# A change to a kernel

A Trainium2 kernel in raw Bass. Each change is traced through the code before it is run; then its result is given, and at the end why.

## The inputs

From the reference program:

~~~python
D_MODEL = 1024
BATCH = 1
SEQ = 256
DEPTH = 2
PLE_DIM = 256
ROPE_THETA = 500000.0
NORM_EPS = 1e-6
Q_BLOCK = 128
DA_HEADS = 4
DA_DQK = 64
DA_DV = 2 * DA_DQK
DA_ROT = DA_DQK // 4
SSD_HEADS = 8
SSD_HEADDIM = 64
SSD_DINNER = SSD_HEADS * SSD_HEADDIM
SSD_GROUPS = 2
SSD_DSTATE = 128
SSD_CONV = 4
SSD_CHUNK = 128
SSD_CONV_DIM = SSD_DINNER + 2 * SSD_GROUPS * SSD_DSTATE
GLA_HEADS = 4
GLA_DK = 64
GLA_DV = 128
GLA_GATE_RANK = 16
GLA_GATE_NORMALIZER = 16.0
GLA_CHUNK = 64
DA_WIDTH = DA_HEADS * DA_DV
GLA_WIDTH = GLA_HEADS * GLA_DV
MIX_WIDTH = DA_WIDTH + SSD_DINNER + GLA_WIDTH
D_FF = -(-8 * D_MODEL // (3 * 256)) * 256
IN_SIZES = (
    DA_HEADS * 2 * DA_DQK,
    DA_HEADS * 2 * DA_DQK,
    DA_WIDTH,
    SSD_DINNER,
    SSD_CONV_DIM,
    SSD_HEADS,
    GLA_HEADS * GLA_DK,
    GLA_HEADS * GLA_DK,
    GLA_WIDTH,
    GLA_WIDTH,
    GLA_GATE_RANK,
)
IN_COLS = sum(IN_SIZES)
IN_SPLITS = tuple(int(v) for v in np.cumsum(IN_SIZES)[:-1])
GRID_W = 64
def setup_inputs(seed=0):
    out = dict(first_inputs(seed))
    for name, value in second_inputs(seed + 1).items():
        if name != "x":
            out[name + "_2"] = value
    return out
def setup_inputs(seed=0):
    import zlib
    import numpy as np
    out = dict(_drawn_inputs(seed))
    spreads = {}
    factors = {'da_q_norm': 5.827,
     'da_k_norm': 5.687,
     'da_lambda_q1': 3.985,
     'da_lambda_k2': 3.571,
     'da_sub_norm': 5.723,
     'ssd_conv_b': 2.929,
     'ssd_norm': 4.286,
     'gla_b_gate': 8.0,
     'gla_norm': 7.376,
     'ffn_norm': 3.332,
     'mla_qa_norm_2': 28.653,
     'ada_b_2': 8.0,
     'norm_pre_2': 3.695,
     'norm_post_2': 7.349,
     'hg_o_norm_2': 8.0,
     'mla_kva_norm_2': 8.0}
    for name, (base, spread) in spreads.items():
        noise = np.random.default_rng([zlib.crc32(name.encode()), seed]).standard_normal(out[name].shape)
        drawn = base * np.exp(spread * noise) if base else spread * noise
        out[name] = __import__('jax').numpy.asarray(drawn.astype(out[name].dtype))
    for name, factor in factors.items():
        out[name] = (out[name] * factor).astype(out[name].dtype)
    return out
~~~

## The kernel

This version passes the check below. Parts that the changes do not touch are left out, as marked.

~~~python
import math
from contextlib import ExitStack
import numpy as np
import concourse.bass as bass
from concourse import mybir
P = 128
D = 1024
S = 256
CTX = 256
DEPTH = 2
EPS = 1e-6
NT = S // P
KC = D // P
PLE = 256
DA_H, DQK, DV = 4, 64, 128
# ... lines 16 to 24 left out
NH = DI // P
PE_D = 64
QR, KVR = D // 4, D // 8
MLA_SCALE = (128 + 64) ** -0.5
# ... lines 29 to 35 stand in the diff
    for name, n in CONST_COLS.items():
        where[name] = (at, at + n)
        at += n
    return where, at
def constants():
    where, width = const_slices()
    c = np.zeros((P, width), np.float32)
    def put(name, value):
        a, b = where[name]
        c[:, a:b] = value
    k, q = np.arange(P)[:, None], np.arange(P)[None, :]
    put("ident", k == q)
    put("upper", k <= q)
# ... lines 49 to 54 stand in the diff
    tok = np.arange(S)
    inv = np.float32(10000.0) ** (-np.arange(0, 32, 2, dtype=np.float32) / np.float32(32))
    ang = np.concatenate([(tok // 64).astype(np.float32)[:, None] * inv,
# ... lines 58 to 62 left out
    for lev in range(NLEV):
# ... lines 64 to 67 left out
class Turns:
# ... lines 69 to 74 left out
    def buf(self, name):
        p = self.at[name] % 2
        return self.area[:, p * 1024:(p + 1) * 1024]
    def wait_free(self, eng, name, i=0):
        k = self.at[name]
        eng.wait_ge(self.free[k % 2], i * (self.n // 2) + k // 2 + 1)
    def wait_filled(self, eng, name, i=0):
        eng.wait_ge(self.filled, i * self.n + (self.start + self.at[name] + 1))
    def wait_filled_before(self, eng, name, i=0):
        eng.wait_ge(self.filled, i * self.n + (self.start - self.n + self.at[name] + 1))
    def done(self, ins):
        ins.then_inc(self.filled, 1)
    def release(self, ins, name):
        ins.then_inc(self.free[self.at[name] % 2], 1)
class Ring:
# ... lines 90 to 97 left out
    def slot(self, name):
        return self.slots[:, self.at[name] % self.r, :]
    def wait_free(self, eng, name, i=0):
        k, f = self.at[name], len(self.free)
        eng.wait_ge(self.free[k % f], i * (self.n // f) + k // f + 1)
    def all_free(self, eng, i=0):
# ... lines 104 to 107 left out
    def wait_ready(self, eng, name, i=0):
# ... lines 109 to 111 left out
    def used(self, ins, name=None):
        ins.then_inc(self.free[self.at[name] % len(self.free) if name else 0], 1)
class Split:
    def __init__(self, high, low, high_ready, low_ready, free, pieces, turns, ends):
        self.high, self.low, self.high_ready, self.low_ready, self.free = high, low, high_ready, low_ready, free
        self.names = [n for n, _ in pieces]
        self.at = {n: k for k, n in enumerate(self.names)}
        self.by = dict(pieces)
        self.n, self.r = len(pieces), high.shape[1]
        assert self.n % self.r == 0
        self.turn = {n: sum(e == self.by[n] for _, e in pieces[:k + 1]) for k, (n, _) in enumerate(pieces)}
        self.per = {e: sum(e == x for _, x in pieces) for e in low_ready}
        self.turns, self.ends = turns, ends
        self.counted = [n for n in self.names if n not in ends]
        assert all(n in ends or n in self.counted[-self.r:] for n in self.names[-self.r:])
    def hi(self, name):
        return self.high[:, self.at[name] % self.r, :]
    def lo(self, name):
        return self.low[:, self.at[name] % self.r, :]
    def wait_free(self, eng, name, i=0):
        k = self.at[name] - self.r
        last = self.names[k]
        if last in self.ends:
            (self.turns.wait_filled if k >= 0 else self.turns.wait_filled_before)(eng, self.ends[last], i)
        else:
            eng.wait_ge(self.free, i * len(self.counted) + (self.counted.index(last) + 1 + (self.r if k >= 0 else self.r - len(self.counted))))
    def high_done(self, ins):
        ins.then_inc(self.high_ready, 1)
    def wait_high(self, eng, name, i=0):
        eng.wait_ge(self.high_ready, i * self.n + self.at[name] + 1)
    def low_done(self, ins, name):
        ins.then_inc(self.low_ready[self.by[name]], 1)
    def wait_low(self, eng, name, i=0):
        eng.wait_ge(self.low_ready[self.by[name]], i * self.per[self.by[name]] + self.turn[name])
    def used(self, ins, name):
        assert name in self.counted
        ins.then_inc(self.free, 1)
def program(nc, d, out):
    f32, f32r, i32 = mybir.dt.float32, mybir.dt.float32r, mybir.dt.int32
    ALU, ACT, AX = mybir.AluOpType, mybir.ActivationFunctionType, mybir.AxisListType
    V, A, T, G = nc.vector, nc.scalar, nc.tensor, nc.gpsimd
    ctx = ExitStack()
    with ctx:
        def sb(name, cols, dt=f32):
            return ctx.enter_context(nc.sbuf_tensor(name, [P, cols], dt))
        sems = {}
        def sem(name):
            if name not in sems:
                sems[name] = ctx.enter_context(nc.semaphore(name))
            return sems[name]
        where, n_const = const_slices()
        cst = sb("cst", n_const)
        C = {n: cst[:, a:b] for n, (a, b) in where.items()}
        ident, upper, ones = C["ident"], C["upper"], C["ones"]
# ... lines 166 to 177 stand in the diff
        def float32r_views(parts):
            cuts = {0, work.shape[1]}
# ... lines 180 to 191 left out
        pm = ctx.enter_context(nc.psum_tensor("pm", [P, 2048], f32))
# ... lines 193 to 195 left out
            def take(self, n):
                self.at += n
                assert self.at <= self.tile.shape[1], self.at
                return self.tile[:, self.at - n:self.at]
        bp = Bump(prm)
        p_qkg, p_lam, p_sub = bp.take(2 * DQK), bp.take(4 * DQK), bp.take(DV)
        p_ssdn, p_glan = bp.take(512), bp.take(GLA_V)
        p_dtb, p_alog, p_dskip = bp.take(8), bp.take(8), bp.take(8)
        p_attn, p_ffn = bp.take(KC), bp.take(KC)
        p_convw, p_convb, p_bgate = bp.take(32), bp.take(8), bp.take(2)
# ... lines 206 to 216 stand in the diff
        xn, aT = w.take(2048), w.take(2048)
        gu = w.take(FC * S)
# ... lines 219 to 221 left out
        dav = w.take(1024)
        sz_at = w.at
# ... lines 224 to 230 stand in the diff
        pT = w.take(NT * PLE)
# ... lines 232 to 237 stand in the diff
        qk_jt = qk.rearrange("p (t j n) -> p t j n", t=NT, j=2)
        pp, psig = mix[:, 0:2048], mix[:, 2048:3072]
# ... lines 240 to 264 left out
        class Event:
            def __init__(self, name, n=1, start=0):
                self.sem, self.n, self.start = sem(name), n, start
            def wait(self, eng, i, k=None):
                eng.wait_ge(self.sem, i * self.n + ((self.n if k is None else k) + self.start))
            def set(self, ins):
                ins.then_inc(self.sem, 1)
# ... lines 272 to 304 left out
        M = Turns(pm, sem("mixer_psum_filled"), [sem("mixer_psum_free0"), sem("mixer_psum_free1")],
                  ["norm0a", "norm0b", "small", "qT", "kT", "gate", "xsT", "score0", "bcum", "score1", "cumb0", "cumb1", "cb", "score2",
                   "state", "kendT", "mod0", "gla_att", "attT0", "modT0", "gla_st0", "gla_st1", "attT1", "pv", "mod1", "ydiag", "yoff", "modT1",
                   "mod2", "gla_out", "mix0", "modT2", "mod3", "mix1", "modT3", "mix2", "norm1a", "norm1b", "hT_a", "hT_b"])
# ... lines 309 to 336 left out
        cols = lambda name, i: d[name][i].rearrange("(c p) -> p c", p=P)
        def rows(name, i):
            return d[name][i].rearrange("(o n) -> o n", o=1).to_broadcast([P, d[name].shape[1]])
        TOK = CTX + S
        TT = TOK // P
        GH = 2
        NG = NH // GH
        J = GH * TT
# ... lines 345 to 347 left out
        oT = w2.take(NH * TOK)
# ... lines 349 to 352 left out
        running = (set0[:, 0:4096], ring[:, 3 * 4096:])
        decays = (set0[:, 4096:], raw[:, 8 * 1024:])
        QB, KF, KB, QF = range(4)
        DB, DF = range(2)
        array = lambda ap, k: ap[:, k * 1024:(k + 1) * 1024]
        k_both, z_in = raw3[:, 4, :], raw3[:, 5, :]
# ... lines 359 to 366 left out
        def halves_of(b, first, second, lev, at=0, width=1024):
            pair = running[b]
            h, base = 1 << lev, pair.offset + first * 1024 + at
            return bass.AP(pair.tensor, base, [list(pair.ap[0]), [2 * h, width // (2 * h)], [(second - first) * 1024 + h, 2], [1, h]])
        k_level = prm[:, 512:1536]
# ... lines 372 to 378 left out
        thousands = lambda ap: ap.rearrange("p (s n) -> p s n", n=1024)
        w3 = Bump(work)
# ... lines 381 to 386 left out
        vv = w3.take(TT * DI)
        vv3 = q3(vv, TT)
        qpe = w3.take(NT * NH * PE_D)
# ... lines 390 to 396 stand in the diff
        rt = vv[:, 6144:8192]
# ... lines 398 to 403 stand in the diff
        HG_ORDER = ("gf", "gb", "q", "v", "z")
        HG_PIECES = ("gf0", "gf1", "gb0", "gb1", "q0", "q1", "v0", "v1", "z0", "z1")
        pair_pieces = [f"{n}_{b}" for b in range(2) for n in HG_PIECES]
        HW = Ring(thousands(oT[:, 6 * 1024:]), [sem(f"hg_weights_ready{k}") for k in range(2)], [sem("hg_slot_free")], [(n, 1) for n in pair_pieces])
# ... lines 408 to 417 stand in the diff
        MGEMM = Turns(pg, sem("mla_gemm_filled"), [sem("mla_gemm_free0"), sem("mla_gemm_free1")],
                      ["y0a", "y0b", "y1a", "y1b", "qkv_c", "qkv_l"] + [f"z{k}" for k in range(4)]
                      + ["qn0", "qn1", "qp0", "qn2", "qn3", "qp1"] + [f"kn{k}" for k in range(8)] + [f"v{k}" for k in range(8)]
# ... lines 421 to 427 stand in the diff
        h_q, h_g, h_v, h_z = Event("hg_q_in"), Event("hg_gates_in", 2), Event("hg_v_in"), Event("hg_z_in")
        h_den, h_f, h_ks = Event("hg_denominators", 2), Event("hg_forget_gates"), Event("hg_k_summed")
# ... lines 430 to 435 stand in the diff
        m_qkv, m_qn, m_z = sem("qkv_in"), sem("latents_normed"), sem("mla_z_in")
        m_aT, m_kT = sem("qaT_in"), sem("kva_kpe_in")
        m_qp, m_qpr, m_qpT, m_kn, m_vv = sem("qpe_in"), sem("qpe_roped"), sem("qpeT_in"), sem("heads_in"), sem("mla_v_in")
        m_mx, m_p, m_pn, m_pT, m_o = sem("score_max"), sem("score_exp"), sem("probs_ready"), sem("probsT_in"), sem("mla_out")
        m_yfs, m_fin = sem("y_final_squares"), sem("out_ready")
# ... lines 441 to 450 stand in the diff
            sp.sem_inc(HS.free, HS.r)
            sp.sem_inc(HGEMM.filled, HGEMM.start)
# ... lines 453 to 456 left out
            GEMM.wait_filled(sp, "pleg1", DEPTH - 1)
            with sp.Fori(0, NG // 2) as n:
                for b in range(2):
                    for name in HG_PIECES:
                        which, half = hg_order[name[:-1]], int(name[-1])
                        HW.wait_free(sp, f"{name}_{b}", n)
                        sp.sem_inc(steps_apart, 1)
                        rows, cols_ = (slice(4 * half, 4 * half + 4), slice(0, 256)) if name[0] in "vz" else (slice(0, KC), slice(P * half, P * half + P))
                        dst = HW.slot(f"{name}_{b}").rearrange("p (c n) -> p c n", n=256 if name[0] in "vz" else P)
                        HW.loaded(sp.dma_start(dst, hg_w[which, n * 2 + b, :, rows, cols_]), f"{name}_{b}")
            HW.all_free(sp, NG // 2)
            HGEMM.wait_filled(sp, "z1", NG // 2 - 1)
            def piece(name, dst, src):
# ... lines 470 to 472 left out
            for n in range(2):
                if n == 1:
                    h_oT.wait(sp, NG - 1)
# ... lines 476 to 491 left out
            sp.dma_start(tok(out[0]), h3).then_inc(out_done, 16)
            sp.wait_ge(out_done, 16)
        def second_pool_early(pool):
            for i in range(DEPTH):
                pool.dma_start(p_pre[:, i * KC:(i + 1) * KC], cols("norm_pre_2", i)).then_inc(loaded_s2, 16)
                pool.dma_start(p_post[:, i * KC:(i + 1) * KC], cols("norm_post_2", i)).then_inc(loaded_s2, 16)
            pool.dma_start(p_qan, cols("mla_qa_norm_2", 0)).then_inc(loaded_s2, 16)
            pool.dma_start(p_kvan, cols("mla_kva_norm_2", 0)).then_inc(loaded_s2, 16)
        def second_pool(pool):
# ... lines 501 to 515 stand in the diff
            act.wait_ge(loaded_ctx, 16)
            for t in range(TT):
                src = xctx3[:, t, :] if t < NT else h3[:, t - NT, :]
# ... lines 519 to 521 left out
                if t == NT - 1:
                    act.wait_ge(e_h.sem, 3 * DEPTH + 1)
            def evac(n, b, name):
                dst, func, scale, event = dict(
                    q=(q_in(b), ACT.Silu, 1.0, h_q), v=(v_in(b), ACT.Copy, 1.0, h_v), z=(z_in, ACT.Silu, 1.0, h_z),
                    gf=(array(running[b], KF), ACT.Exp, -1.0, h_g), gb=(array(running[b], KB), ACT.Exp, -1.0, h_g))[name]
                HGEMM.wait_filled(act, f"{name}{b}", n)
                HGEMM.release(A.activation(dst, HGEMM.buf(f"{name}{b}"), func, scale=scale), f"{name}{b}")
                event.set(act.drain())
            def high(n, b, *names):
                for piece in names:
                    name = f"{piece}_{b}"
                    HW.wait_ready(act, name, n)
# ... lines 535 to 572 stand in the diff
                    HM.wait_filled(act, name, g)
                    HM.release(A.copy(hkendT[:, k * 768:(k + 1) * 768], HM.buf(name)[:, 0:768]), name)
                    h_keT.set(act.drain())
                if nxt:
# ... lines 577 to 604 stand in the diff
                MM.release(A.copy(gtb[:, s * D:(s + 1) * D], MM.buf(f"gt{s}")), f"gt{s}")
                act.drain().then_inc(m_gtb, 1)
# ... lines 607 to 628 left out
            MM.wait_filled(act, "gt2")
# ... lines 630 to 634 left out
            MM.wait_filled(act, "kvpe")
# ... lines 636 to 681 left out
        def second_pe(pe):
            def mm(out_, lhsT, rhs, first=True, last=True):
                return T.matmul(out_, lhsT, rhs, start=first, stop=last)
            def tr(out_, in_):
                return T.transpose(out_, in_, ident)
# ... lines 687 to 702 left out
            def project(n, b, unit):
                name, half = HG_ORDER[unit // 2], unit % 2
                pieces = [f"{name}{k}_{b}" for k in range(2)]
                if half == 0:
                    HGEMM.wait_free(pe, f"{name}{b}", n)
                o_ = HGEMM.buf(f"{name}{b}")
                if name in ("v", "z"):
                    if half == 0:
                        for p_ in pieces:
                            HS.wait_low(pe, p_, n)
                    wt = [tuple(x.rearrange("p (c n) -> p c n", n=256) for x in (HS.hi(p_), HS.lo(p_))) for p_ in pieces]
# ... lines 714 to 717 left out
                else:
                    HS.wait_low(pe, pieces[half], n)
                    wt = [x.rearrange("p (c n) -> p c n", n=P) for x in (HS.hi(pieces[half]), HS.lo(pieces[half]))]
                    for c in range(KC):
                        last = triple(o_[:, half * 512:(half + 1) * 512], [x[:, c, :] for x in wt], hT_split[c], c == 0, c == KC - 1)
                if half:
# ... lines 724 to 737 stand in the diff
                h_q.wait(pe, n * 2 + b)
                turns.wait_free(pe, "diag", turn)
                for j in range(J):
                    cs = slice(j * P, (j + 1) * P)
                    last = mm(turns.buf("diag")[:, cs], k_both[:, cs], q_in(b)[:, cs])
                turns.done(last)
            def out_head(n, hd, tiles=range(TT)):
# ... lines 745 to 751 left out
                wt = MW.slot(name).rearrange("p (c n) -> p c n", c=KC)
                for t in tiles:
                    y_ = f"y{n}{'ab'[t // 2]}"
                    last = mm(MGEMM.buf(y_)[:, (t % 2) * 512:(t % 2 + 1) * 512], oT3[:, hd, t * P:(t + 1) * P], wt[:, c, :], hd == 0, hd == NH - 1)
                    if hd == NH - 1 and t % 2:
                        MGEMM.done(last)
# ... lines 758 to 764 stand in the diff
                    if nxt:
                        for unit in units:
                            project(*nxt, unit)
                    else:
                        for _ in range(heads):
# ... lines 770 to 779 stand in the diff
                    HM.wait_free(pe, name, g)
                    for c, t in enumerate(tiles):
                        for a in range(GH):
# ... lines 783 to 789 stand in the diff
                    HM.wait_free(pe, name, g)
                    for c, t in enumerate(tiles):
                        for a in range(GH):
# ... lines 793 to 797 left out
                else:
                    HM.wait_free(pe, "diag", g)
# ... lines 800 to 803 left out
                HM.wait_free(pe, "o", g)
                for t in range(TT):
                    for a in range(GH):
                        o_ = HM.buf("o")[:, (t * GH + a) * P:(t * GH + a + 1) * P]
                        cs = slice((a * TT + t) * P, (a * TT + t + 1) * P)
                        parts = [(maps[:, cs], v4[:, t, a, :])]
                        if t > 0:
                            parts.append((array(running[b], QF)[:, cs], states5[:, t - 1, 0, a, :]))
                        if t != 1:
                            parts.append((array(running[b], QB)[:, cs], states5[:, {0: 0, 3: 1, 2: 2}[t], 1, a, :]))
# ... lines 814 to 835 stand in the diff
                MM.wait_free(pe, name)
                for c in range(2):
                    last = mm(MM.buf(name)[:, c * 512:(c + 1) * 512], ones, dg[:, c * 512:(c + 1) * 512])
                MM.done(last)
            h_oT.wait(pe, NG - 1)
# ... lines 841 to 849 left out
            wt = MW.slot("qkv")[:, 0:KC * 448].rearrange("p (c n) -> p c n", c=KC)
# ... lines 851 to 859 left out
            MW.used(pe.drain())
            pe.wait_ge(m_gt, 3)
            spread("gt2")
            for k in range(4):
# ... lines 864 to 866 left out
                wt = MW.slot(name).rearrange("p (c n) -> p c n", c=KC)
# ... lines 868 to 871 left out
                MW.used(pe.drain())
            pe.wait_ge(m_qn, 1)
            MM.wait_free(pe, "qaT")
# ... lines 875 to 878 left out
            MM.wait_free(pe, "kvpe")
# ... lines 880 to 957 left out
            for k in range(4):
# ... lines 959 to 968 left out
                MW.used(pe.drain())
        def second_dve(dve):
            dve.wait_ge(loaded_s2, 16 * (2 * DEPTH + 2))
# ... lines 972 to 981 left out
            def stream_norm(xc_, dst, sq, sig, streams=range(2)):
                for s in streams:
                    dve.wait_ge(sq, s + 1)
# ... lines 985 to 992 left out
            def stream_in(names, i, sig, split=False, streams=range(2)):
                for a in (2 * s_ + f_ for s_ in streams for f_ in range(2)):
# ... lines 995 to 997 left out
                    for c in range(4):
                        k, cs = 4 * f + c, slice(s * S, (s + 1) * S)
                        dst = hT_split[k][0][:, cs] if split else hT3[:, k, cs]
                        last = V.tensor_scalar(dst, MM.buf(name)[:, c * S:(c + 1) * S], g1[:, 2 * k + m_:2 * k + m_ + 1],
                                               mods4[:, i, k, m_:m_ + 1], ALU.mult, ALU.add)
                    if split:
# ... lines 1004 to 1009 left out
                        for c in range(4):
                            hi, lo = (x[:, s * S:(s + 1) * S] for x in hT_split[4 * f + c])
                            last = V.tensor_tensor(lo, y_[:, c * S:(c + 1) * S], hi.bitcast(f32), ALU.subtract)
                        dve.drain()
# ... lines 1014 to 1023 stand in the diff
            maps3 = q3(maps, J)
            j3 = lambda ap: q3(ap, J)
# ... lines 1026 to 1037 left out
            def queries_in(n, b):
# ... lines 1039 to 1041 left out
                h_ops.set(dve.drain())
# ... lines 1043 to 1051 left out
                V.tensor_tensor(dec[:, :, :, 0, 0], dec[:, :, :, 0, 0], dec[:, :, :, 1, 0], ALU.mult)
                dve.drain()
            def keep(lev, turns, name, turn):
# ... lines 1055 to 1076 stand in the diff
                    V.tensor_copy(states5[:, 0, k, :, :], src[:, 0])
                    dve.drain()
# ... lines 1079 to 1085 left out
                    HM.release(last, name)
                h_S.set(dve.drain())
# ... lines 1088 to 1124 stand in the diff
                dve.drain().then_inc(m_gt, 1)
            diag(ctx_lat[0], 1)
# ... lines 1127 to 1179 left out
                last = V.tensor_scalar(qaT[:, c * S:(c + 1) * S], MM.buf("qaT")[:, c * S:(c + 1) * S], p_qan[:, c:c + 1], None, ALU.mult)
# ... lines 1181 to 1235 left out
        def _(sp):
# ... lines 1237 to 1250 left out
            def layer_parameters(i):
# ... lines 1252 to 1265 left out
                for dst, src in small_loads:
                    sp.dma_start(dst, src).then_inc(loaded_prm, 16)
# ... lines 1268 to 1271 left out
            with sp.Fori(0, DEPTH) as i:
# ... lines 1273 to 1304 left out
                for k, name in enumerate(ple_pieces):
                    if k < 4:
                        piece(name, i, (lambda s: whole2(s[:, 0:512]), wp[:, :, 256 * k:256 * k + 256]))
                    else:
                        piece(name, i, (whole8, wpg[:, :, 256 * (k - 4):256 * (k - 4) + 256]))
            second_sp(sp)
# ... lines 1311 to 1316 stand in the diff
            with pool.Fori(0, DEPTH) as i:
                pool.dma_start(p_attn, cols("attn_norm", i)).then_inc(loaded_attn, 16)
# ... lines 1319 to 1338 left out
        def _(act):
# ... lines 1340 to 1343 left out
            A.activation(scc, scc, ACT.Silu).then_inc(silu_c, 1)
            act.wait_ge(loaded_h, 16)
            with act.Fori(0, DEPTH) as i:
                def squares(k, turn):
                    e_h.wait(act, i, turn)
# ... lines 1349 to 1358 left out
                def q_and_k():
# ... lines 1360 to 1365 left out
                    A.copy(kTz4[0:64, :, 0, :], kTb[0:64])
                    M.release(A.copy(kTz4[64:128, :, 1, :], kTb[64:128]), "kT")
# ... lines 1368 to 1374 stand in the diff
                    e_xs.set(A.activation(xc, xc, ACT.Silu))
                def gate_logs():
                    e_abs.wait(act, i)
                    A.activation(gax, gax, ACT.Exp, scale=-1.0)
                    A.activation(dtl, dtl, ACT.Exp, scale=-1.0)
                    A.activation(aneg, p_alog, ACT.Exp)
                    A.activation(lam[:, 2:4], lam[:, 0:2], ACT.Exp)
                    act.drain()
                    A.activation(gax, gax, ACT.Ln, bias=1.0)
                    A.activation(dtl, dtl, ACT.Ln, bias=1.0)
                    e_ln.set(act.drain())
# ... lines 1386 to 1478 left out
        def _(pe):
# ... lines 1480 to 1482 left out
            with pe.Fori(0, DEPTH) as i:
                def mm(out_, lhsT, rhs, first=True, last=True):
                    return T.matmul(out_, lhsT, rhs, start=first, stop=last)
                def tr(out_, in_):
                    return T.transpose(out_, in_, ident)
# ... lines 1488 to 1525 left out
                def columns_by_tokens(name, a_T, places, turn=None):
                    for hf in range(2):
                        wt = weights(f"{name}_{hf}", KC, 256)
# ... lines 1529 to 1540 left out
                def rows_to_width(turns, pieces, lhs):
# ... lines 1542 to 1544 left out
                    for name in pieces:
                        wt = weights(name, 2, D)
# ... lines 1547 to 1564 left out
                wt = weights("small", KC, 24)
# ... lines 1566 to 1576 left out
                def modulation(k):
                    M.wait_free(pe, f"mod{k}", i)
                    for a in range(3 * k, 3 * k + 3):
# ... lines 1580 to 1586 stand in the diff
                        W.used(last, f"ada{a}")
                def modulation_columns(k):
# ... lines 1589 to 1595 stand in the diff
                    keys = (t + 1) * P
                    for k, m_ in enumerate(maps):
# ... lines 1598 to 1767 left out
        def bc(ap, shape, *axes):
            for a in axes:
                ap = ap.unsqueeze(a)
            return ap.to_broadcast([P, *shape])
# ... lines 1772 to 1783 left out
        def group_rstd(dve, y, sq, groups, width, x=None):
# ... lines 1785 to 1797 left out
                V.tensor_scalar(ang[:, t * 8:t * 8 + 8], C["inv_freq"], posf[:, t:t + 1], None, ALU.mult)
# ... lines 1799 to 1822 left out
                def release(ins, name):
                    M.release(ins, name)
# ... lines 1825 to 2142 left out
~~~

## The check

Each version is built for the chip and then run in the instruction-level simulator with its race detector on. The run must end, and the outputs must be finite and agree with the reference within bounds. A version can fail by a data race, a semaphore race, a deadlock, NaN or inf, wrong values, a read of memory that it has not written, or a refusal by the build. The simulator fills memory that was never written with NaN and refuses most reads of bytes that still belong to an earlier tile.

## Change 1, to the kernel above

~~~diff
--- before.py
+++ after.py
@@ -29,7 +29,7 @@
 C_DAQ, C_DAK, C_DAV, C_Z, C_XBC, C_DT = 0, 512, 1024, 1536, 2048, 3072
 C_GQ, C_GV, C_GG, C_LR = 3080, 3592, 4104, 4616
 NLEV = 7
-CONST_COLS = dict(ident=128, upper=128, chunk_upper=128, causal=256, ones=128, inv_freq=8,
+CONST_COLS = dict(ident=128, upper=128, chunk_upper=128, causal=256, ones=128, inv_freq=8, streams=2,
                   ax_cos=NT * 32, ax_sin=NT * 32)
 def const_slices():
     at, where = 0, {}
@@ -49,6 +49,7 @@
     put("chunk_upper", (k <= q) & (k // 64 == q // 64))
     put("causal", np.concatenate([np.zeros((P, P)), np.where(q <= k, 0.0, -1e30)], axis=1))
     put("ones", 1.0)
+    put("streams", k % 32 == np.arange(2)[None, :])
     put("inv_freq", np.float32(500000.0) ** (-np.arange(0, ROT, 2, dtype=np.float32) / np.float32(ROT)))
     init = [0.8 - 0.6 * math.exp(-0.3 * i) for i in range(DEPTH)]
     lam = np.array([[[v, 1.0 - v]] * P for v in init], np.float32)
@@ -166,12 +167,12 @@
         h = sb("h", NT * D)
         h3 = h[:].rearrange("p (t n) -> p t n", t=NT)
         prm = sb("prm", 1712)
-        prm2 = sb("prm2", 340)
+        prm2 = sb("prm2", 340 + 30 * KC)
         posi = sb("posi", NT, i32)
         with nc.sbuf_tensor("ring", [P, 4 * 4096], f32) as ring:
             pass
         ring_r = sb("ring_r", 4 * 4096, f32r)
-        with nc.sbuf_tensor("work", [P, 31800], f32) as work:
+        with nc.sbuf_tensor("work", [P, 31536], f32) as work:
             pass
         start = lambda ap: ap.offset % work.shape[1]
         views = []
@@ -206,11 +207,11 @@
         p_wg2, p_li = bp.take(256), bp.take(2)
         convw3 = p_convw.rearrange("p (j c) -> p j c", j=4)
         b2 = Bump(prm2)
-        scc, p_adab, mods = b2.take(2 * KC), b2.take(24), b2.take(DEPTH * 48)
+        scc, p_adab, mods = b2.take(32 * KC), b2.take(24), b2.take(DEPTH * 48)
         p_pre, p_post, p_qan, p_kvan = b2.take(DEPTH * KC), b2.take(DEPTH * KC), b2.take(QR // P), b2.take(1)
         g1, gtp = b2.take(2 * KC), b2.take(2 * KC)
         st_a, st_b, st_c, st_m = b2.take(8), b2.take(8), b2.take(8), b2.take(8)
-        scc3 = scc.rearrange("p (c s) -> p c s", s=2)
+        scc3 = scc.rearrange("p (c s) -> p c s", s=32)
         mods4 = mods.rearrange("p (i c s) -> p i c s", i=DEPTH, s=2)
         q3 = lambda ap, a: ap.rearrange("p (a b) -> p a b", a=a)
         w = Bump(work)
@@ -224,7 +225,7 @@
         sz, sg, gqk, gv = (w.take(1024) for _ in range(4))
         xbc = w.take(8 * 259)
         xc, mix = w.take(2048), w.take(NT * MIX)
-        xde, st, bmT = w.take(512), w.take(512), w.take(256)
+        xde, st = w.take(512), w.take(512)
         gxa = w.take(1024)
         gx, gax, kendT = gxa[:, 0:512], gxa[:, 512:1024], gxa[:, 0:768]
         geb, gei, gqd, gqA, gqB, gkA, gkB = (w.take(512) for _ in range(7))
@@ -232,6 +233,7 @@
         kinvz, gatT, cbm, Sz = xn[:, 0:1024], xn[:, 1024:2048], aT[:, 0:512], aT[:, 512:2048]
         attn = qk[:, 0:1536]
         xh, xdt = xbc[:, 0:1024], xbc[:, 1024:2048]
+        bmT = gatT[:, 0:256]
         at1T, mod_rows = gqk, gqk[:, 0:768]
         ptok, junk = mix[:, 0:512], big
         gqA_to_gkB = work[:, w.at - 2560:w.at - 512]
@@ -390,7 +392,7 @@
         qpeT = w3.take(NH // 2 * S)
         kpeT2 = w3.take(2 * TOK)
         kvaT, qaT = w3.take(TOK), w3.take(2 * S)
-        gtb2 = w3.take(D)
+        gtb2 = prm[:, 512:512 + D]
         qkv = vv[:, 2048:2048 + 2 * 448]
         kvc = vv[:, 4096:4096 + 2 * 192]
         kpe = vv[:, 5120:5120 + TT * P]
@@ -398,6 +400,7 @@
         x3n, xctx_m = set0[:, 0:4096], vv[:, 0:2048]
         hq_tmp = qpeT
         n_a2, n_b2, n_c2 = p_lam[:, 0:8], p_lam[:, 8:16], p_lam[:, 16:24]
+        p_ogain = p_lam[:, 24:25]
         pr_ = qpe
         prT = work[:, 29696:29696 + 1024]
         y3 = knT[:, 0:2048]
@@ -408,10 +411,10 @@
         PAIR = [f"{n}{b}" for b in range(2) for n in HG_ORDER]
         HGEMM = Turns(pg, sem("hg_gemm_filled"), [sem("hg_gemm_free0"), sem("hg_gemm_free1")], PAIR, ahead=True)
         hg_last_of = {n: n[:-3] + n[-1] for n in pair_pieces if n[0] in "vz" or n[-3] == "1"}
-        HS = Split(thousands(ring_r[:, 0:4096]), thousands(ring_r[:, 4096:8192]), sem("hg_high_ready"), dict(pool=sem("hg_low_ready")),
-                   sem("hg_split_free"), [(n, "pool") for n in pair_pieces], HGEMM, hg_last_of)
+        HS = Split(thousands(ring_r[:, 0:4096]), thousands(ring_r[:, 4096:8192]), sem("hg_high_ready"), dict(dve=sem("hg_low_ready")),
+                   sem("hg_split_free"), [(n, "dve") for n in pair_pieces], HGEMM, hg_last_of)
         HM = Turns(pm, sem("hg_psum_filled"), [sem("hg_psum_free0"), sem("hg_psum_free1")],
-                   [f"lev{v}" for v in range(NLEV)] + ["keF", "keB", "stF", "stB", "diag", "o", "oT"])
+                   [f"lev{v}" for v in range(1, NLEV)] + ["keF", "keB", "stF", "stB", "diag", "o", "lev0", "oT"])
         m_pieces = ([(f"hgo{k}", 1) for k in range(4)] + [("qkv", 1)] + [(f"z{k}", 1) for k in range(4)]
                     + [("qb0", 1), ("qb1", 1), ("kvb", 1)] + [(f"mo{k}", 1) for k in range(4)])
         MW = Ring(ring3, [sem(f"mla_weights_ready{s}") for s in range(4)], [sem("mla_slot_free")], m_pieces)
@@ -421,7 +424,7 @@
                       + [f"s{k}" for k in range(NH)] + ["out_t0", "out_t1"])
         heads_order = [f"{n}{k}" for k in range(NH) for n in ("pT", "o")]
         MM = Turns(pm, sem("mla_psum_filled"), [sem("mla_psum_free0"), sem("mla_psum_free1")],
-                   ["h0", "h1", "h2", "h3", "diag", "gt0", "gt1", "n0", "n1", "n2", "n3", "gt2", "qaT", "kvpe", "qpeT0", "qpeT1"] + heads_order)
+                   ["h0", "h1", "h2", "h3", "diag", "lev0", "gt0", "gt1", "n0", "n1", "n2", "n3", "gt2", "qaT", "kvpe", "qpeT0", "qpeT1"] + heads_order + ["none"])
         all_turns = [HGEMM, HM, MGEMM, MM]
         loaded_s2, loaded_ctx, loaded_on, loaded_mask = sem("second_params_loaded"), sem("ctx_loaded"), sem("second_gains_loaded"), sem("masks_loaded")
         s2_sq, s2_xn, s2_hT, s2_g = sem("hg_squares"), sem("hg_rows_normed"), sem("hg_input_ready"), sem("hg_done")
@@ -430,6 +433,7 @@
         h_ops, h_klev = Event("hg_operands", NLEV), Event("hg_level_keys", NLEV)
         h_iops, h_keT = Event("hg_state_operands"), Event("hg_kendT_in", 2)
         h_S, h_map, h_og, h_oT = Event("hg_states"), Event("hg_maps"), Event("hg_out_normed"), Event("hg_oT_in")
+        h_oz, h_sq = Event("hg_out_gated"), Event("hg_out_squares")
         h_free = Event("hg_raw_used")
         m_gt, m_gtb, m_y, m_ysq = sem("post_gains"), sem("post_gains_in"), sem("y_in"), sem("y_squares")
         m_x, m_xn, m_hT, m_sq = sem("ctx_updated"), sem("mla_rows_normed"), sem("mla_input_ready"), sem("mla_squares")
@@ -441,10 +445,15 @@
         hg_w = d["hg_w_in_2"][0].rearrange("(c p) (k g n) -> k g p c n", p=P, k=5, g=NG)
         hg_order = {"q": 0, "v": 1, "gf": 2, "gb": 3, "z": 4}
         tok = lambda ap: ap.rearrange("(t p) n -> p t n", p=P)
-        def pairs_loop(eng, body):
-            with eng.Fori(0, NG // 2 - 1) as n:
-                body(n, True)
-            body(NG // 2 - 1, False)
+        def all_groups(eng, group):
+            group(0, 0, (0, 1), (1, 0), None)
+            with eng.Fori(0, NG // 2 - 2) as n:
+                group(n, 1, (n + 1, 0), (n + 1, 1), n * 2)
+                group(n + 1, 0, (n + 1, 1), (n + 2, 0), n * 2 + 1)
+            n = NG // 2 - 2
+            group(n, 1, (n + 1, 0), (n + 1, 1), n * 2)
+            group(n + 1, 0, (n + 1, 1), None, n * 2 + 1)
+            group(n + 1, 1, None, None, n * 2 + 2)
         def second_sp(sp):
             for r in (HW, MW):
                 sp.sem_inc(r.free[0], r.r)
@@ -501,15 +510,8 @@
             pool.wait_ge(e_h.sem, 3 * DEPTH)
             pool.dma_start(xctx3, tok(d["ctx_2"][0])).then_inc(loaded_ctx, 16)
             pool.wait_ge(e_h.sem, 3 * DEPTH + 1)
-            pool.dma_start(p_sub, rows("hg_o_norm_2", 0)).then_inc(loaded_on, 16)
+            pool.dma_start(p_ogain, cols("hg_o_norm_2", 0)).then_inc(loaded_on, 16)
             pool.dma_start(oT[:, 2048:2048 + (NLEV + 1) * P], d["hmask"]).then_inc(loaded_mask, 16)
-            with pool.Fori(0, NG // 2) as n:
-                for b in range(2):
-                    for piece in HG_PIECES:
-                        name = f"{piece}_{b}"
-                        HS.wait_high(pool, name, n)
-                        HW.used(G.tensor_tensor(HS.lo(name), HW.slot(name), HS.hi(name).bitcast(f32), ALU.subtract), name)
-                        HS.low_done(pool.drain(), name)
             h_free.wait(pool, NG - 1)
             pool.dma_start(q3(xctx_m, NT), tok(d["ctx_2"][0])).then_inc(loaded_ctx, 16)
         def second_act(act):
@@ -535,38 +537,50 @@
                     HS.wait_free(act, name, n)
                     A.activation(HS.hi(name), HW.slot(name), ACT.Copy)
                     HS.high_done(act.drain())
-            def forget_gates(n, b):
+            def gate_logs(n, b):
                 h_den.wait(act, n * 2 + b)
                 A.activation(decays[b], decays[b], ACT.Ln)
                 act.drain()
+            def forget_gates(n, b):
                 A.activation(decays[b], decays[b], ACT.Exp, scale=-1.0)
                 h_f.set(act.drain())
-            def group(n, b, nxt, after):
+            def keys_of_level(n, b, lev):
                 g = n * 2 + b
-                def keys_of_level(lev):
-                    h_ops.wait(act, g, lev + 1)
-                    A.copy(k_level.rearrange("p (n r m) -> p n r m", r=2, m=1 << lev), halves_of(b, KF, KB, lev))
-                    h_klev.set(act.drain())
-                keys_of_level(0)
+                h_ops.wait(act, g, lev + 1)
+                A.copy(k_level.rearrange("p (n r m) -> p n r m", r=2, m=1 << lev), halves_of(b, KF, KB, lev))
+                h_klev.set(act.drain())
+            def out_transposed(g):
+                HM.wait_filled(act, "oT", g)
+                dst = oT.rearrange("p (g n) -> p g n", g=NG)
+                dst = dst[:, g, :] if isinstance(g, int) else dst[:, bass.ds(g, 1), :].rearrange("p a n -> p (a n)")
+                HM.release(A.activation(dst, HM.buf("oT"), ACT.Copy, scale=p_ogain), "oT")
+                h_oT.set(act.drain())
+            def group(n, b, nxt, after, prev):
+                g = n * 2 + b
                 if nxt:
-                    high(*nxt, "gb0", "gb1")
-                keys_of_level(1)
-                keys_of_level(2)
+                    high(*nxt, "gb0")
+                keys_of_level(n, b, 1)
+                if nxt:
+                    high(*nxt, "gb1")
+                if prev is not None:
+                    out_transposed(prev)
+                keys_of_level(n, b, 2)
                 if nxt:
                     high(*nxt, "q0")
                     evac(*nxt, "gf")
-                keys_of_level(3)
-                if nxt:
                     high(*nxt, "q1")
-                keys_of_level(4)
+                keys_of_level(n, b, 3)
+                keys_of_level(n, b, 4)
                 if nxt:
                     evac(*nxt, "gb")
-                    high(*nxt, "v0", "v1")
-                keys_of_level(5)
+                    high(*nxt, "v0")
+                keys_of_level(n, b, 5)
+                if nxt:
+                    high(*nxt, "v1")
+                    gate_logs(*nxt)
+                keys_of_level(n, b, 6)
                 if nxt:
                     forget_gates(*nxt)
-                keys_of_level(6)
-                if nxt:
                     evac(*nxt, "q")
                     high(*nxt, "z0", "z1")
                 for k, name in enumerate(("keF", "keB")):
@@ -577,28 +591,31 @@
                     evac(*nxt, "v")
                 if after:
                     high(*after, "gf0", "gf1")
-                HM.wait_filled(act, "oT", g)
-                dst = oT.rearrange("p (g n) -> p g n", g=NG)
-                dst = dst[:, g, :] if isinstance(n, int) else dst[:, bass.ds(g, 1), :].rearrange("p a n -> p (a n)")
-                HM.release(A.copy(dst, HM.buf("oT")), "oT")
-                h_oT.set(act.drain())
                 if nxt:
+                    keys_of_level(*nxt, 0)
+                HM.wait_filled(act, "o", g)
+                for j in range(J):
+                    A.activation(array(running[b], QB)[:, j * P:(j + 1) * P], HM.buf("o")[:, j * P:(j + 1) * P], ACT.Square, accum_out=st_a[:, j:j + 1])
+                h_sq.set(act.drain())
+                if nxt:
+                    h_oz.wait(act, g)
                     evac(*nxt, "z")
             high(0, 0, *HG_PIECES[:4])
             evac(0, 0, "gf")
             high(0, 0, "q0", "q1")
             evac(0, 0, "gb")
             high(0, 0, "v0", "v1")
+            gate_logs(0, 0)
             forget_gates(0, 0)
             evac(0, 0, "q")
             high(0, 0, "z0", "z1")
             evac(0, 0, "v")
             high(0, 1, "gf0", "gf1")
             evac(0, 0, "z")
-            def body(n, more):
-                group(n, 0, (n, 1), (n + 1, 0) if more else None)
-                group(n, 1, (n + 1, 0) if more else None, (n + 1, 1) if more else None)
-            pairs_loop(act, body)
+            keys_of_level(0, 0, 0)
+            act.wait_ge(loaded_on, 16)
+            all_groups(act, group)
+            out_transposed(NG - 1)
             act.wait_ge(m_gt, 1)
             for s in range(2):
                 MM.wait_filled(act, f"gt{s}")
@@ -724,14 +741,20 @@
                     HGEMM.done(last)
                 elif name not in ("v", "z"):
                     HS.used(last, pieces[half])
-            def level(n, b, lev):
-                g = n * 2 + b
+            def level(n, b, lev, turns, turn):
                 name = f"lev{lev}"
-                h_klev.wait(pe, g, lev + 1)
-                HM.wait_free(pe, name, g)
+                h_klev.wait(pe, n * 2 + b, lev + 1)
+                turns.wait_free(pe, name, turn)
                 for j in range(J):
                     cs = slice(j * P, (j + 1) * P)
-                    last = mm(HM.buf(name)[:, cs], k_level[:, cs], halves_of(b, QB, QF, lev, j * P, P))
+                    last = mm(turns.buf(name)[:, cs], k_level[:, cs], halves_of(b, QB, QF, lev, j * P, P))
+                turns.done(last)
+            def out_transposes(g, b):
+                h_og.wait(pe, g)
+                HM.wait_free(pe, "oT", g)
+                for a in range(GH):
+                    for t in range(TT):
+                        last = tr(HM.buf("oT")[:, (a * TT + t) * P:(a * TT + t + 1) * P], array(running[b], QF)[:, (t * GH + a) * P:(t * GH + a + 1) * P])
                 HM.done(last)
             def diagonal(n, b, turns, turn):
                 h_ks.wait(pe, n * 2 + b)
@@ -758,7 +781,7 @@
                 if c == KC - 1 and TT - 1 in tiles:
                     MW.used(pe.drain())
             FWD, BWD = (0, 1, 2), (1, 0, 3)
-            def group(n, b, nxt):
+            def group(n, b, nxt, after, prev):
                 g = n * 2 + b
                 heads_out = iter(range(NH - GH))
                 def between(units, heads):
@@ -770,10 +793,13 @@
                             out_head(0, next(heads_out))
                 if not nxt:
                     h_z.wait(pe, NG - 1)
-                    h_oT.wait(pe, NG - 2)
-                for lev in range(NLEV):
-                    level(n, b, lev)
-                    between([lev], 1)
+                    h_oT.wait(pe, NG - 3)
+                between([0], 0)
+                if prev is not None:
+                    out_transposes(prev, 1 - b)
+                for lev in range(1, NLEV):
+                    level(n, b, lev, HM, g)
+                    between([lev], 2 - lev % 2)
                 v4 = v_in(b).rearrange("p (t a v) -> p t a v", t=TT, a=GH)
                 h_iops.wait(pe, g)
                 for name, src, tiles in (("keF", KF, FWD), ("keB", KB, BWD)):
@@ -783,7 +809,7 @@
                             last = tr(HM.buf(name)[:, (c * GH + a) * P:(c * GH + a + 1) * P],
                                       array(running[b], src)[:, (a * TT + t) * P:(a * TT + t + 1) * P])
                     HM.done(last)
-                between([7], 4)
+                between([7], 1)
                 h_v.wait(pe, g)
                 for k, (name, tiles) in enumerate((("stF", FWD), ("stB", BWD))):
                     h_keT.wait(pe, g, k + 1)
@@ -814,22 +840,22 @@
                         for k, (l_, r_) in enumerate(parts):
                             last = mm(o_, l_, r_, k == 0, k == len(parts) - 1)
                 HM.done(last)
-                between([9], 2)
-                h_og.wait(pe, g)
-                HM.wait_free(pe, "oT", g)
-                for a in range(GH):
-                    for t in range(TT):
-                        last = tr(HM.buf("oT")[:, (a * TT + t) * P:(a * TT + t + 1) * P], array(running[b], QF)[:, (t * GH + a) * P:(t * GH + a + 1) * P])
-                HM.done(last)
+                if not nxt:
+                    h_oT.wait(pe, NG - 2)
+                between([9], 3)
+                if nxt:
+                    level(*nxt, 0, HM, g)
+                else:
+                    HM.wait_free(pe, "lev0", g)
+                    HM.done(tr(HM.buf("lev0")[:, 0:P], ident))
             for unit in range(8):
                 project(0, 0, unit)
             diagonal(0, 0, MM, 0)
             for unit in range(8, 10):
                 project(0, 0, unit)
-            def body(n, more):
-                group(n, 0, (n, 1))
-                group(n, 1, (n + 1, 0) if more else None)
-            pairs_loop(pe, body)
+            level(0, 0, 0, MM, 0)
+            all_groups(pe, group)
+            out_transposes(NG - 1, 1)
             pe.wait_ge(m_gt, 1)
             dg = maps
             def spread(name):
@@ -1014,10 +1040,17 @@
                     MM.release(last, name)
                 dve.drain().then_inc(sig, 1)
             mod_gains(0)
+            def low(n, b, *names):
+                for piece in names:
+                    name = f"{piece}_{b}"
+                    HS.wait_high(dve, name, n)
+                    HW.used(V.tensor_tensor(HS.lo(name), HW.slot(name), HS.hi(name).bitcast(f32), ALU.subtract), name)
+                    HS.low_done(dve.drain(), name)
             stream_norm(xctx3, x2n3, s2_sq, s2_xn)
+            low(0, 0, "gf0")
             stream_in("h", 0, s2_hT, True)
+            low(0, 0, "gf1", "gb0", "gb1")
             dve.wait_ge(loaded_mask, 16)
-            dve.wait_ge(loaded_on, 16)
             V.tensor_copy(hmask, oT[:, 2048:2048 + (NLEV + 1) * P])
             dve.drain()
             mask3 = hmask.rearrange("p (l n) -> p l n", l=NLEV + 1)
@@ -1055,22 +1088,28 @@
                 turns.wait_filled(dve, name, turn)
                 dve.sem_inc(steps_apart, 1)
                 turns.release(V.copy_predicated(maps3, bc(mask3[:, lev, :], [J, P], 1), j3(turns.buf(name))), name)
-            def group(n, b, nxt):
+            def group(n, b, nxt, after, prev):
                 g = n * 2 + b
-                o_, sq = array(running[b], QF), array(running[b], QB)
+                o_ = array(running[b], QF)
                 tF, tB = array(decays[b], DF), array(decays[b], DB)
+                lows = (("gf1",), ("gb0",), ("gb1",), ("q0", "q1"), ("v0",), ("v1",), ())
                 for lev in range(NLEV):
-                    HM.wait_filled(dve, f"lev{lev}", g)
+                    turns, turn = (HM, g) if lev else (MM, 0) if prev is None else (HM, prev)
+                    turns.wait_filled(dve, f"lev{lev}", turn)
                     dve.sem_inc(steps_apart, 1)
                     grow(b, lev, h_ops if lev < NLEV - 1 else h_iops)
-                    keep(lev, HM, f"lev{lev}", g)
+                    keep(lev, turns, f"lev{lev}", turn)
                     if nxt and lev == 2:
                         denominators(*nxt, 0)
                     if nxt and lev == 4:
                         denominators(*nxt, 1)
+                    if nxt:
+                        low(*nxt, *lows[lev])
                     if nxt and lev == 6:
                         keys(*nxt)
                 h_map.set(dve.drain())
+                if nxt:
+                    low(*nxt, "z0", "z1")
                 for k, (name, tiles, tot) in enumerate((("stF", (0, 1, 2), tF), ("stB", (1, 0, 3), tB))):
                     HM.wait_filled(dve, name, g)
                     src = HM.buf(name)[:, 0:768].rearrange("p (c a v) -> p c a v", c=3, a=GH)
@@ -1088,37 +1127,35 @@
                 if nxt:
                     queries_in(*nxt)
                 HM.wait_filled(dve, "o", g)
-                HM.release(V.tensor_copy(o_, HM.buf("o")), "o")
+                h_z.wait(dve, g)
+                V.tensor_tensor(o_, HM.buf("o"), z_in, ALU.mult)
+                h_oz.set(dve.drain())
                 if nxt:
                     keep(NLEV, HM, "diag", g)
                 else:
                     HM.wait_filled(dve, "diag", g)
                     HM.release(dve.drain(), "diag")
-                dve.drain()
-                V.tensor_tensor(sq, o_, o_, ALU.mult)
-                dve.drain()
-                V.tensor_reduce(st_a[:, 0:J], j3(sq), AX.X, ALU.add)
-                dve.drain()
-                V.tensor_scalar(st_b[:, 0:J], st_a[:, 0:J], 1.0 / P, EPS, ALU.mult, ALU.add)
+                    HM.wait_filled(dve, "lev0", g)
+                    HM.release(dve.drain(), "lev0")
+                if after:
+                    low(*after, "gf0")
+                h_sq.wait(dve, g)
+                HM.release(V.tensor_scalar(st_b[:, 0:J], st_a[:, 0:J], 1.0 / P, EPS, ALU.mult, ALU.add), "o")
                 dve.drain()
                 rsqrt(dve, st_c[:, 0:J], st_b[:, 0:J], st_m[:, 0:J])
                 V.tensor_tensor(j3(o_), j3(o_), bc(st_c, [J, P], 2), ALU.mult)
-                dve.drain()
-                V.tensor_tensor(j3(o_), j3(o_), bc(p_sub, [J, P], 1), ALU.mult)
-                dve.drain()
-                h_z.wait(dve, g)
-                V.tensor_tensor(o_, o_, z_in, ALU.mult)
                 h_og.set(dve.drain())
                 h_free.set(dve.drain())
             denominators(0, 0, 0)
+            low(0, 0, "q0", "q1")
             denominators(0, 0, 1)
+            low(0, 0, "v0", "v1")
             keys(0, 0)
+            low(0, 0, "z0", "z1")
             keep(NLEV, MM, "diag", 0)
             queries_in(0, 0)
-            def body(n, more):
-                group(n, 0, (n, 1))
-                group(n, 1, (n + 1, 0) if more else None)
-            pairs_loop(dve, body)
+            low(0, 1, "gf0")
+            all_groups(dve, group)
             mod_gains_post = gtp.rearrange("p (c s) -> p c s", s=2)
             def diag(s, count):
                 V.tensor_tensor(q3(maps, KC), bc(ident, [KC, P], 1), bc(mod_gains_post[:, :, s], [KC, P], 2), ALU.mult)
@@ -1311,6 +1348,8 @@
         @block.gpsimd
         def _(pool):
             pool.dma_start(posi[:], d["positions"][0].rearrange("(t p) -> p t", p=P)).then_inc(loaded_pos, 16)
+            G.memset(scc, 0.0)
+            pool.drain()
             pool.dma_start(scc3[:, :, 0], d["c_2"][0].rearrange("(c p) -> p c", p=P)).then_inc(loaded_c, 16)
             pool.dma_start(scc3[:, :, 1], d["c_ctx_2"].rearrange("(c p) -> p c", p=P)).then_inc(loaded_c, 16)
             second_pool_early(pool)
@@ -1368,7 +1407,7 @@
                     e_kT.set(act.drain())
                 def modulation_rows(k):
                     M.wait_filled(act, f"mod{k}", i)
-                    M.release(A.copy(mod_rows[0:2, :], M.buf(f"mod{k}")[0:2, 0:768]), f"mod{k}")
+                    M.release(A.copy(mod_rows, M.buf(f"mod{k}")[:, 0:768]), f"mod{k}")
                     e_mrow.set(act.drain())
                 def silu_conv():
                     e_conv.wait(act, i)
@@ -1580,7 +1619,8 @@
                         W.wait_ready(pe, f"ada{a}", i)
                         wt = W.slot(f"ada{a}").rearrange("p (c n) -> p c n", c=KC)
                         for c in range(KC):
-                            last = mm(M.buf(f"mod{k}")[0:2, (a % 3) * 256:(a % 3 + 1) * 256], scc3[:, c, :], wt[:, c, :], c == 0, c == KC - 1)
+                            rows_ = slice(c % 4 * 32, c % 4 * 32 + 32)
+                            last = mm(M.buf(f"mod{k}")[rows_, (a % 3) * 256:(a % 3 + 1) * 256], scc3[:, c, :], wt[:, c, :], c < 4, c >= 4)
                         if a % 3 == 2:
                             M.done(last)
                             last = pe.drain()
@@ -1589,7 +1629,7 @@
                     e_mrow.wait(pe, i, k + 1)
                     M.wait_free(pe, f"modT{k}", i)
                     for c in range(6):
-                        last = mm(M.buf(f"modT{k}")[:, 2 * c:2 * c + 2], mod_rows[0:2, c * P:(c + 1) * P], ident[0:2, 0:2])
+                        last = mm(M.buf(f"modT{k}")[:, 2 * c:2 * c + 2], mod_rows[:, c * P:(c + 1) * P], C["streams"])
                     M.done(last)
                 def scores(name, maps, t):
                     M.wait_free(pe, name, i)
~~~

### Trace

1. The hunks, in order.
   - Constants: `streams=2` is added.
   - `prm2` grows to 340+30*KC; `work` shrinks to 31536.
   - `scc` takes 32*KC, with 32 columns per chunk.
   - `bmT` becomes `gatT[:, 0:256]`; `gtb2` becomes `prm[:, 512:1536]`; `p_ogain` is `p_lam[:, 24:25]`.
   - `HS` lows move from pool to dve. HM loses `lev0` at the front and gains it before `oT`. MM gains `lev0` and `none`.
   - Events `h_oz` and `h_sq` are new. `all_groups` replaces `pairs_loop`.
   - Pool: the low loop is removed and the gain is loaded as a column.
   - ACT: new order, delayed `out_transposed`, squares read from PSUM. PE: level 0 one group early, `oT` one group late. DVE: lows, gating from PSUM.
   - Modulation: four 32-partition quadrants, summed by `streams`.

2. Space. `prm2` has 580 columns; the takes are 256+24+96+16+16+2+1+16+16+32 = 475. The total SBUF change is +240+2-264 = -22 columns, so it does not grow. The `work` takes cannot all be summed because lines 219 to 221 are left out. The window `gqA_to_gkB` ends 512 before `w.at`, which is `pT`, as before. This closes on the printed lines.

3. Modulation. For a=0, c=0..3 write partitions 0, 32, 64 and 96 with `c < 4` as start; c=4..7 add to the same quadrants. Could one start erase another open group? The Trainium skill's PSUM page says the cleared region is the bank times the quadrants written, so the four groups are independent. For a=1 the bank of a=0 is cleared again, but that group is complete and only bits are cleared. The outputs start at multiples of 32, which are legal column tiles.
   Columns 2 to 31 of each chunk come from `G.memset(scc, 0.0)`, followed by `pool.drain()` before both DMAs; Silu of 0 is 0. `mod_rows` is now written on all 128 partitions from PSUM rows that are all written. `k % 32 == q` adds the four partial sums for streams 0 and 1. Closed.

4. Aliases. `gtb2` shares bytes with `k_level`. The last level reads it in the last group; gt2 is copied much later, after `h_oT.wait(pe, NG - 1)`. `p_ogain` is at column 24 of `p_lam`, beyond `n_c2` (16:24). It is loaded behind `e_h.sem` 3*DEPTH+1, and ACT waits `loaded_on`. The writers and readers of `bmT` and `gatT` are in left-out lines; in the turn list `cb` and `state` precede `gla_att`, which agrees with disjoint lifetimes but does not prove them.

5. Group count. `oT[:, 6*1024:]` feeds a ring in an array of NH*512 columns, so NH is 16 and NG is 8. `all_groups`: group 0; Fori n=0,1 gives 1,2 and 3,4; then n=2 gives 5, 6, 7. `prev` is n*2=0 for group 1, n*2+1 for group 2, and 6 for group 7. Correct.

6. HM turns. There are 14: lev1..lev6 at 0..5, keF 6, keB 7, stF 8, stB 9, diag 10, o 11, lev0 12, oT 13. PE follows that order: level 0 of the next group ends group g, and `out_transposes(prev, 1 - b)` precedes lev1.
   The lev1 wait of group g needs free0 at 7g+1, including lev0, which DVE releases in `keep(0)`. The lev2 wait needs free1 at 7g+1, including oT, released by ACT before `keys_of_level(n, b, 2)`. No cycle.
   At the start MM has diag at 4 (buffer 0) and lev0 at 5 (buffer 1). HM lev1 in buffer 0 is behind `h_klev`, behind `grow(b, 0)`, after DVE consumed diag. HM lev2 in buffer 1 is behind `grow(b, 1)`, after `keep(0)`. The last group fills lev0 with a dummy transpose and DVE releases it. MM now has 18+32 = 50 turns, even.

7. Weights, preamble. HW has two slots. gb0 needs DVE's low of gf0, placed before `stream_in`; gb1 needs gf1's, after it. ACT then evacuates gf; `denominators(0, 0, 0)` can run, then low q0,q1. ACT evacuates gb before v0; v0 and v1 need q0 and q1 used. `gate_logs` follows the second denominator. z0 and z1 need lows v0, v1, which precede `keys`. No cycle.

8. Weights, a middle group. ACT high gb1 needs gf1 used, which DVE does at lev 0. High q0 needs gb0 (lev 1). High q1 needs gb1, which follows `denominators(*nxt, 0)`, which needs evac gf; evac gf precedes high q1. Units 1, 2, 3 run after levels 1, 2, 3. Evac gb follows keys of level 4; v0 needs q0 (lev 3). v1's low is at lev 5, after ACT's high v1. `keys(*nxt)` at lev 6 follows `forget_gates`. z lows follow `h_map`; the next gf highs need them. Group 6 with `after` None and group 7 with `nxt` None skip matching pieces. Closed.

9. Operand hazards. DVE's `queries_in` overwrites QF of the other running set, which `out_transposes(prev, ...)` reads. PE does those before lev1, and DVE is past lev6 and stF waits; matmuls complete in order. `k_level` of next level 0 is written after `h_ops` from `queries_in`, which follows the fills of all levels. `z_in` is overwritten only after `h_oz.wait(act, g)`. QB as squares scratch is written after "o" is filled, so PE's reads are over. Closed.

10. Output maths. DVE writes o*z and ACT sums squares of ungated o into 8 columns of `st_a`, and J = 8. The scale is 1/P plus EPS; rstd multiplies, and the gain is applied after transposition, where partitions are head channels. `hg_o_norm_2` as `cols` gives one value per partition. The product is the old one, reordered.

11. Heads in the last group. Levels give 1+2+1+2+1+2 = 9, then 1 and 3. The [8] call is left out; the old 7+4+2 suggests one there, and 9+1+1+3 = 14 = NH-GH. `h_oT.wait(pe, NG - 3)` covers heads 0 to 11, and at most 11 are used before `h_oT.wait(pe, NG - 2)`.

12. PSUM "o". Both ACT and DVE execute `HM.wait_filled(..., "o", g)` and then read `HM.buf("o")`; nothing orders the two reads. Is that a conflict? The Trainium skill's PSUM page says two engines on one bank and quadrant collide on hardware, reads against reads included. So on the chip this is a real hazard. For memory contents there is no write: the release of "o" comes after `h_sq.wait` and after the drain of `h_oz`, so PE cannot overwrite either read. Whether the simulator's detector counts two reads as a bank conflict is not shown by the lines. It stays open as the main risk.

13. Weighing. The semaphore chains, slots, counts and arithmetic close. The riskiest access is ACT's Square from "o" beside DVE's product; against PE's next write it is closed by `h_sq.wait(dve, g)` before the release, but the read pair stays unordered, so a bank-conflict report is the leading failure. The `bmT` alias ranks second. The forecast is a pass, with B the strongest alternative.

Verdict before the run: it passes the check (chance of passing: 64 in 100).

### Result

The version failed with a data race.

~~~text
PsumBankConflict: PSUM bank conflict (core 0): DVE READ(pm) and the earlier Activation READ(pm) both use PSUM bank 6, partitions 0-31, and nothing orders them: the earlier instruction is Activation instruction #312 and engine DVE is only synchronized with Activation instructions through #304.
Prior Instruction I-2105 : ACT Activation out=[dt.float32@work_set+22912:[[31536, 128], [1, 128]], dt.float32@prm2_set+446:[[580, 128], [1, 1]]] in=[dt.float32@pm_set+1408:[[2048, 128], [1, 128]], 0, 1, 0] func=ActivationFunctionType.Square 
Current Instruction I-11687 : DVE TensorTensor wait:S[hg_z_in]>=1 out=[dt.float32@work_set+25600:[[31536, 128], [1, 1024]]] in=[dt.float32@pm_set+1024:[[2048, 128], [1, 1024]], dt.float32@work_set+17408:[[31536, 128], [1, 1024]]] op=AluOpType.mult 
~~~

## Trying a fix

Step 12 found this pair: Activation #312, the `ACT.Square` at `pm_set+1408`, and the DVE product I-11687 from `pm_set+1024` read bank 6, while DVE is synchronized only through #304. `h_oz.wait(act, g)` stands after the squares; it has to precede them in every group.

~~~diff
--- before.py
+++ after.py
@@ -595,9 +595,9 @@
                     keys_of_level(*nxt, 0)
                 HM.wait_filled(act, "o", g)
+                h_oz.wait(act, g)
                 for j in range(J):
                     A.activation(array(running[b], QB)[:, j * P:(j + 1) * P], HM.buf("o")[:, j * P:(j + 1) * P], ACT.Square, accum_out=st_a[:, j:j + 1])
                 h_sq.set(act.drain())
                 if nxt:
-                    h_oz.wait(act, g)
                     evac(*nxt, "z")
             high(0, 0, *HG_PIECES[:4])
~~~

DVE drains its product before `h_oz`, ACT squares only after it, and DVE releases "o" after `h_sq`, so all accesses to those banks are ordered. DVE needs nothing from ACT between the new wait and `h_oz`, so no cycle appears, and `z_in` stays protected for the next evacuation. No count or space changes. The remaining risk is a fault hidden behind this early stop, such as the `bmT` alias or the unprinted out-head calls. Chance of passing: 83 in 100.

The patched version passed the check.

The run confirms that with `h_oz` before the squares the check reports no conflict and no deadlock; the patched version was not run on a chip. The patch cures the fault. The try says that `h_oz.wait(act, g)` "has to precede" the squares, but the rule asks only for an order: a DVE product placed behind `h_sq.wait(dve, g)` would order the pair as well. The patch gives up an overlap: the first Square waits for DVE's product over both banks of "o", although ACT could read one while DVE reads the other. The gating from PSUM and ACT's squares stay. The printed lines show no second place to mend.

## Why change 1 failed

Two engines that touch one PSUM bank in the same quadrant must be ordered, two reads included. That is the message's rule, and the Trainium skill's PSUM page agrees. Before the change DVE alone read "o", by `V.tensor_copy`, and squared the SBUF copy. A chip would be harmed where the reads overlap: that page measured an error and mostly wrong data for ScalarE and VectorE reads.

The trace in hindsight. Step 12 reached the exact pair and wrote "nothing orders the two reads", cited the page that calls reads against reads a collision, then left the point open because "Whether the simulator's detector counts two reads as a bank conflict is not shown by the lines". The detour through PE's next write did not bear on it: no write is needed. The cited page and the two `wait_filled` calls on one turn were enough to forecast the failure before the run.

Step 13 then forecast a pass although its own leading fault was unanswered.

The `bmT` alias, ranked second, is untouched in the patched version, which passed. The counts of steps 2, 5, 6 and 11 recount correctly.

To carry over. When a change makes ScalarE and VectorE both read one matmul result straight from PSUM, check that a semaphore orders the two reads within each bank and quadrant; a wait of both on the same fill does not.
